# Two-branch attention, gated merge, product-key expert layer and final norm

A Trainium2 kernel in Tile, and a series of changes to it. Each change is traced through the code, then its result is given.

The kernel projects a normalised input, runs two attention branches, merges them through gates, and ends with a product-key expert layer and a final norm. Most matmul operands are split into two rounded parts, and three matmuls per product accumulate in PSUM. `scores` takes the top 16 keys of each half-query with `top16`, and the generator `route` combines both halves into expert numbers and weights, advanced step by step between other work. Most token columns then pass through all experts in blocks, while the remaining tokens gather expert rows by indirect DMA. Pools with few slots per tag hold the data, and the recorded reads and writes of each tile give the waits between engines.

## The inputs

The reference program's inputs, by name, type and shape:

~~~text
x: float32 [1, 512, 2048]
positions: int32 [1, 512]
meta_tokens: float32 [16, 2048]
norm_mix_g: float32 [1, 2048]
w_in: float32 [1, 2048, 8256]
mla_q_norm_g: float32 [1, 512]
mla_w_uq: float32 [1, 512, 1536]
mla_kv_norm_g: float32 [1, 512]
mla_w_uk: float32 [1, 512, 1024]
mla_w_uv: float32 [1, 512, 1024]
w_branch_a: float32 [1, 1024, 2048]
w_branch_b: float32 [1, 1024, 2048]
w_out: float32 [1, 2048, 2048]
norm_ffn_g: float32 [1, 2048]
peer_w_q: float32 [1, 2048, 2048]
peer_sub_keys: float32 [1, 8, 2, 128, 128]
peer_u: float32 [1, 16384, 2048]
peer_v: float32 [1, 16384, 2048]
final_norm_g: float32 [2048]
~~~

## The kernel

This version passes the check below. Parts that the changes do not touch are left out, as marked.

~~~python
import math
from contextlib import ExitStack
import numpy as np
import concourse.bass as bass
import concourse.tile as tile
from concourse import mybir
F32 = mybir.dt.float32
F32R = mybir.dt.float32r
BF16 = mybir.dt.bfloat16
I32 = mybir.dt.int32
U32 = mybir.dt.uint32
AF = mybir.ActivationFunctionType
ALU = mybir.AluOpType
AX = mybir.AxisListType
PSUM = bass.MemoryType.PSUM
DRAM = bass.MemoryType.DRAM
NOSYNC = mybir.DependencyInfo(mybir.DependencyClass.NoSync, mybir.DependencyReason.DATA)
SYNC = mybir.DependencyInfo(mybir.DependencyClass.Sync, mybir.DependencyReason.DATA)
P = 128
D = 2048
KC = D // P
SEQ = 512
META = 16
LEN = SEQ + META
EPS = 1e-6
NEG = -1e30
H = 8
QL = 512
ROPE = 64
NK = 128
NE = NK * NK
TOPK = 16
TA = SEQ - P
NB = 42
RB = P // NB
PB, KB = NB * RB, -(-P // RB)
ND = TA - NB
NT = 3
GRP = 4
TB = 32
NBT = -(-ND // TB)
QM, QS = 3, 5
NG = NK // GRP
STAY = (6, 7)
STEPS = [[(g, q) for q in ((0, 1, 2) if i % 2 == 0 else (3, 4, 5)) for g in (i - 1, i) if 0 <= g < NG] +
         [(i, q) for q in STAY if i < NG] for i in range(NG + 1)]
BLOCKS = [b for step in STEPS for b in step]
assert len(set(BLOCKS)) == len(BLOCKS) == 8 * NG
IN_SPLITS = (512, 512, 64, 1024, 1024, 1024, D, D)
OFFS = np.cumsum((0,) + IN_SPLITS)
CONST = {}
MIXER_CONST = ("tri", "perm", "neg", "qlo", "negrow", "freq", "sign", "halfpi")
def _constants():
    p = np.arange(P)
    cols = {
        "ident": np.eye(P),
        "ones": np.ones((P, P)),
        "tri": (p[:, None] >= p[None, :]),
        "perm": (p[:, None] == (p[None, :] ^ 32)),
        "neg": np.where(p[None, :] <= p[:, None], NEG, 0.0),
        "qlo": np.where(p[None, :] < 64, 1.0, 0.0) * np.ones((P, 1)),
        "negrow": np.full((P, 64), NEG),
        "freq": (10000.0 ** (-((p % 32) / 32.0)))[:, None],
        "sign": np.where(p % 64 < 32, -1.0, 1.0)[:, None],
        "iota": np.arange(TOPK)[None, :] * np.ones((P, 1)),
        "first": np.where(np.arange(TOPK) < 4, 16 * np.arange(TOPK), 48 + 4 * np.arange(TOPK))[None, :] * np.ones((P, 1)),
        "sel": (p[:, None] // RB == np.arange(NB)[None, :]),
        "eps": np.full((P, 1), EPS),
        "halfpi": np.full((P, 1), math.pi / 2),
    }
    out = []
    for part in range(2):
        arrs, o = [], 0
        for k, v in cols.items():
            if (k in MIXER_CONST) == bool(part):
# ... lines 76 to 78 left out
                arrs.append(v)
        out.append(np.ascontiguousarray(np.concatenate(arrs, axis=1)))
    return out
CONST_ARR = _constants()
GAINS = {"mix": (0, 16), "q": (16, 20), "kv": (20, 24), "ffn": (24, 40), "fin": (40, 56)}
FRONT = []
# ... lines 85 to 105 left out
FIDX = {n: i for i, n in enumerate(FRONT)}
def _layout(x, positions, meta_tokens, norm_mix_g, w_in, mla_q_norm_g, mla_w_uq, mla_kv_norm_g,
# ... lines 108 to 113 left out
    def blk(w):
        n = w.shape[0] // P
        return np.ascontiguousarray(w.reshape(n, P, P).transpose(1, 0, 2)).reshape(P, n * P)
    def half(w, hf):
        return blk(w[hf * 1024:(hf + 1) * 1024])
    def tile_of(name, m, hf):
        c = slice(m * P, (m + 1) * P)
        seg = {"cq": 0, "ckv": 1, "sq": 3, "sk": 4, "sv": 5, "ga": 6, "gb": 7}
        if name in seg:
            o = OFFS[seg[name]] + m * P
            return half(w_in[:, o:o + P], hf)
        if name == "kr":
            w = w_in[:, OFFS[2]:OFFS[3]]
            return half(np.concatenate([w, w], axis=1), hf)
        if name in ("uq", "uqr", "uk"):
            if name == "uk":
# ... lines 130 to 166 left out
def _two_pi_pieces(scale):
    out, rest = [], 2.0 * math.pi * scale
    for _ in range(4):
        e = math.frexp(rest)[1]
        q = math.ldexp(math.floor(math.ldexp(rest, 11 - e)), e - 11)
        out.append(q)
        rest -= q
    return out
def body(tc, nc, a, dbg=None):
    V, S, T, G, SP = nc.vector, nc.scalar, nc.tensor, nc.gpsimd, nc.sync
    top = ExitStack()
    cp = top.enter_context(tc.tile_pool(name="const", bufs=1, side="left"))
    wp = top.enter_context(tc.tile_pool(name="weights", bufs=3, side="left"))
    pp = top.enter_context(tc.tile_pool(name="psum", bufs=8, space=PSUM))
    dp = top.enter_context(tc.tile_pool(name="dram", bufs=1, space=DRAM))
    def ps_tile(name="ps"):
        return pp.tile([P, 512], F32, name=name, tag="ps")
    more = {"n": 0, "pool": None, "of": (4, (1,))}
    def raw_half():
        return wp.tile([P, 1024], F32, name="wr", tag="wr", bufs=4)
    def wtile(src, eng=None, parts=False):
# ... lines 188 to 191 left out
        hi = w_.tile([P, 1024], F32R, name="wh", tag="wh")
        lo = w_.tile([P, 1024], F32R, name="wl", tag="wl")
        def load(s):
            SP.dma_start(raw[:, s], src[:, s])
            more["last"] = S.activation(hi[:, s], raw[:, s], AF.Copy)
            more["lo"] = (eng or V).tensor_sub(lo[:, s], raw[:, s], hi[:, s].bitcast(F32))
# ... lines 198 to 201 left out
    def front(name, m=0, hf=0, eng=None, parts=False):
        return wtile(a["front"][FIDX[(name, m, hf)]], eng, parts)
    def mm3(ps, wh, wl, xh, xl, start, stop):
        T.matmul(ps, wl, xh, start=start, stop=False)
        T.matmul(ps, wh, xl, start=False, stop=False)
        T.matmul(ps, wh, xh, start=False, stop=stop)
    def split(hi, lo, src, eng=None):
        S.activation(hi, src, AF.Copy)
        (eng or V).tensor_sub(lo, src, hi.bitcast(F32))
    def dump(name, ap):
        if dbg is not None and name in dbg:
            SP.dma_start(dbg[name], ap)
    def ln_exp(after=None):
        ins = S.preload_act_table_set("natural_log_exp_and_others")
        if after is not None:
            tc.add_manual_dep(ins.ins, after.ins.name, NOSYNC, reason="after the last function of another set")
    ln_exp()
    gn = cp.tile([P, 56], F32, name="gn")
    SP.dma_start(gn, a["gains"])
    csts = [cp.tile([P, CONST_ARR[0].shape[1]], F32, name="cst")]
    def C(k):
        return csts[CONST[k][0]][:, CONST[k][1]:CONST[k][2]]
    def gain(k):
        return gn[:, GAINS[k][0]:GAINS[k][1]]
    ident, ones = C("ident"), C("ones")
    gates = dp.tile([2, KC, P, SEQ], F32, name="gates")
    ht_d = dp.tile([KC, P, SEQ], F32, name="ht_d")
    gwb_d = dp.tile([NB, RB * KB], F32, name="gwb_d")
    eob_d = dp.tile([NB, RB * KB], I32, name="eob_d")
    h_d = dp.tile([NG, P, GRP, ND], F32, name="h_d")
    g_d = dp.tile([NG, P, NBT, GRP, TB], F32, name="g_d")
    def rstd(out, ssq, n, dim, pool, tags=("rs_v", "rs_r", "rs_t"), bufs=None):
        w = n // (2 if n > 512 else 1)
        for c0 in range(0, n, w):
            ps = ps_tile()
            T.matmul(ps[:, :w], ones, ssq[:, c0:c0 + w], start=True, stop=True)
            v = pool.tile([P, 512], F32, name="rs_v", tag=tags[0], bufs=bufs)
            r0 = pool.tile([P, 512], F32, name="rs_r", tag=tags[1], bufs=bufs)
            t = pool.tile([P, 512], F32, name="rs_t", tag=tags[2], bufs=bufs)
# ... lines 241 to 249 left out
    mp = mixer.enter_context(tc.tile_pool(name="mixer", bufs=1, side="left"))
    csts.append(mp.tile([P, CONST_ARR[1].shape[1]], F32, name="cst_m"))
    tri_r = mp.tile([P, P], F32R, name="tri_r")
    ones_r = mp.tile([P, P], F32R, name="ones_r")
    bf = mp.tile([P, 3 * P + 64], BF16, name="bf")
    ident_b, neg_b, qlo_b, negrow_b = bf[:, :P], bf[:, P:2 * P], bf[:1, 2 * P:3 * P], bf[:1, 3 * P:]
    cos_t = mp.tile([P, LEN], F32, name="cos_t")
    sin_t = mp.tile([P, LEN], F32, name="sin_t")
    cqs = mp.tile([P, 4, SEQ], F32, name="cqs")
    ckvs = mp.tile([P, 4, LEN], F32, name="ckvs")
    krs = mp.tile([P, LEN], F32, name="krs")
    yb = mp.tile([P, H, SEQ], F32, name="yb")
    stage = ExitStack()
    xp = stage.enter_context(tc.tile_pool(name="x", bufs=1, side="right"))
    xh = xp.tile([P, KC, LEN], F32R, name="xh")
    xl = xp.tile([P, KC, LEN], F32R, name="xl")
    rx = xp.tile([P, LEN], F32, name="rx")
    ssx = xp.tile([P, LEN], F32, name="ssx")
    QC = [(META, SEQ)]
    KCOLS = [(0, 264), (264, 264)]
    def proj(name, m, cols):
        pss = [ps_tile() for _ in cols]
        for hf in range(2):
            wh, wl = front(name, m, hf)
            for k in range(8):
                kk = hf * 8 + k
                s = slice(k * P, (k + 1) * P)
                for ps, (c0, n) in zip(pss, cols):
                    mm3(ps[:, :n], wh[:, s], wl[:, s], xh[:, kk, c0:c0 + n], xl[:, kk, c0:c0 + n],
                        kk == 0, kk == KC - 1)
        return pss
    first = [ps_tile(), ps_tile()]
    with tc.tile_pool(name="load", bufs=3, side="right") as lp:
        def load_x(c):
            raw = lp.tile([P, LEN], F32, name="raw", bufs=KC)
            SP.dma_start(raw, a["xt"][c])
            more["xh"] = S.activation(xh[:, c], raw, AF.Copy, scale=gain("mix")[:, c:c + 1])
            more["xl"] = V.scalar_tensor_tensor(xl[:, c], raw, gain("mix")[:, c:c + 1], xh[:, c].bitcast(F32),
                                   ALU.mult, ALU.subtract)
            raws.append(raw)
# ... lines 290 to 305 left out
        for c, raw in enumerate(raws):
            sq = S.activation(ssx if c == 0 else raw, raw, AF.Square)
            tc.add_manual_dep(sq.ins, more["xh"].ins.name, NOSYNC, reason="after the parts")
            if c:
                add = V.tensor_add(ssx, ssx, raw)
                tc.add_manual_dep(add.ins, more["xl"].ins.name, NOSYNC, reason="after the parts")
# ... lines 312 to 319 left out
    ap_ = stage.enter_context(tc.tile_pool(name="sba", bufs=1, side="right"))
    def evac(dst, pss, cols):
        for ps, (c0, n) in zip(pss, cols):
            o = c0 - cols[0][0]
            ins = V.tensor_mul(dst[:, o:o + n], ps[:, :n], rx[:, c0:c0 + n])
        return ins
    def lora_sum(raw, n, tag):
        ssq = ap_.tile([P, LEN], F32, name="lssq", tag=tag, bufs=1)[:, :n]
        for m in range(4):
            if m == 0:
                G.tensor_mul(ssq, raw[:, m], raw[:, m])
            else:
                sq = ap_.tile([P, LEN], F32, name="lsq", tag="ex", bufs=1)[:, :n]
                G.tensor_mul(sq, raw[:, m], raw[:, m])
                G.tensor_add(ssq, ssq, sq)
        return ssq
    def lora_norm(raw, ssq, n, gk):
        r = ap_.tile([P, LEN], F32, name="lr", tag="ex", bufs=1)[:, :n]
        rstd(r, ssq, n, QL, ap_, ("spl", "vh", "vl"))
        for m in range(4):
            V.scalar_tensor_tensor(raw[:, m], raw[:, m], gain(gk)[:, m:m + 1], r, ALU.mult, ALU.mult)
# ... lines 341 to 349 left out
    SO = (0, 512, 912, 1184, 1328, 1344)
    SN = (512, 400, 272, 144, 16)
    SJ = (0, 112, 240, 368, 496)
    SG = ((0, (0,)), (512, (1,)), (912, (2, 3, 4)))
    kh = ap_.tile([P, 640], F32R, name="kh")
    kl = ap_.tile([P, 640], F32R, name="kl")
    vr = ap_.tile([P, 640], F32, name="vr")
# ... lines 357 to 361 left out
    def sb_q(h):
        qh = ap_.tile([P, SEQ], F32R, name="qh", bufs=2)
        ql = ap_.tile([P, SEQ], F32R, name="ql", bufs=2)
        qraw = vr[:, :SEQ]
        evac(qraw, proj("sq", h, QC), QC)
        split(qh, ql, qraw)
        qhl[h] = (qh, ql)
    def sb_k(h):
        kraw = ap_.tile([P, 1344], F32, name="kraw", tag="ex")[:, :LEN]
        evac(kraw, proj("sk", h, KCOLS), KCOLS)
        split(kh[:, :LEN], kl[:, :LEN], kraw)
    def sb_v(h):
        evac(vr, proj("sv", h, KCOLS), KCOLS)
    def sb_vt(h):
        vh = ap_.tile([P, 5, P], F32R, name="vh")
        vl = ap_.tile([P, 5, P], F32R, name="vl")
        for t0, n in ((0, 4), (4, 1)):
            ps = ps_tile()
            for j in range(n):
                T.transpose(ps[:, j * P:(j + 1) * P], vr[:, (t0 + j) * P:(t0 + j + 1) * P], ident)
            o = ps[:, :n * P].rearrange("p (j d) -> p j d", d=P)
            split(vh[:, t0:t0 + n], vl[:, t0:t0 + n], o)
        vhl[h] = (vh, vl)
    def sb_z(h):
        qh, ql = qhl.pop(h)
        zs = ap_.tile([P, 1344], F32, name="zs")
        ex = ap_.tile([P, 1344], F32, name="ex")
        sph = ap_.tile([P, 1344], F32R, name="sph")
        spl = ap_.tile([P, 1344], F32R, name="spl")
# ... lines 391 to 410 left out
        rsh = ap_.tile([P, 832], F32R, name="rsh")
        rsl = ap_.tile([P, 832], F32R, name="rsl")
# ... lines 413 to 415 left out
    def sb_c(h):
# ... lines 417 to 433 left out
        ah = ap_.tile([P, 1344], F32R, name="ah", tag="sph")
        al = ap_.tile([P, 1344], F32R, name="al", tag="spl")
        split(ah, al, zs)
        sp_hl[h] = (ah, al)
    def sb_av(h):
        ah, al = sp_hl.pop(h)
        vh, vl = vhl.pop(h)
        ps = ps_tile()
        for t in range(5):
            e = slice(SO[t], SO[t + 1])
            T.matmul(ps[:, SJ[t]:], vl[:, t], ah[:, e], start=(t == 0), stop=False)
            T.matmul(ps[:, SJ[t]:], vh[:, t], al[:, e], start=False, stop=False)
            if t:
                T.matmul(ps[:, SJ[t]:], vh[:, t], ah[:, e], start=False, stop=False)
        T.matmul(ps, vh[:, 0], ah[:, :512], start=False, stop=True)
        S.activation(yb[:, h], ps, AF.Copy)
    gate_todo = [(m, gi) for m in range(KC) for gi in range(2)]
    def gate(n):
        for _ in range(n):
            m, gi = gate_todo.pop(0)
            gt = ap_.tile([P, SEQ], F32, name="gt", bufs=2)
            ev = evac(gt, proj(("ga", "gb")[gi], m, QC), QC)
            S.dma_start(gates[gi, m], gt)
    def rotary():
        pi_ = ap_.tile([P, LEN], I32, name="pi_", tag="zs", bufs=1)
        ang = ap_.tile([P, LEN], F32, name="ang", tag="ex", bufs=1)
        k1 = ap_.tile([P, LEN], F32, name="k1", tag="sph", bufs=1)
        k0 = ap_.tile([P, LEN], F32, name="k0", tag="spl", bufs=1)
# ... lines 462 to 512 left out
    yp = yap.enter_context(tc.tile_pool(name="ya", bufs=1, side="right", reuse_waits="tile"))
    ya = yp.tile([P, H, SEQ], F32, name="ya")
    stage = ExitStack()
    lp = stage.enter_context(tc.tile_pool(name="mla", bufs=1, side="right", reuse_waits="tile"))
    cqh = lp.tile([P, 4, SEQ], F32R, name="cqh")
    cql = lp.tile([P, 4, SEQ], F32R, name="cql")
    ckh = lp.tile([P, 4, LEN], F32R, name="ckh")
    ckl = lp.tile([P, 4, LEN], F32R, name="ckl")
    krh = lp.tile([P, LEN], F32R, name="krh")
    krl = lp.tile([P, LEN], F32R, name="krl")
# ... lines 523 to 525 left out
    def rope(dh, dl, raw, cols):
        for c0, n in cols:
            o = c0 - cols[0][0]
            ps = ps_tile()
            T.matmul(ps[:, :n], C("perm"), raw[:, o:o + n], start=True, stop=True)
            t1 = lp.tile([P, SEQ], F32, name="t1", bufs=1)[:, :n]
            t2 = lp.tile([P, SEQ], F32, name="t2", bufs=1)[:, :n]
            G.tensor_mul(t1, raw[:, o:o + n], cos_t[:, c0:c0 + n])
            V.tensor_mul(t2, ps[:, :n], sin_t[:, c0:c0 + n])
            V.tensor_add(t1, t1, t2)
            split(dh[:, o:o + n], dl[:, o:o + n], t1)
    def values(hf):
        vnh = lp.tile([P, 5, 512], F32R, name="vnh")
        vnl = lp.tile([P, 5, 512], F32R, name="vnl")
# ... lines 540 to 552 left out
    def lora(w, j, xh_, xl_, cols):
        wh, wl = w
        pss = [ps_tile() for _ in cols]
        for k in range(4):
            s = slice(j * 512 + k * P, j * 512 + (k + 1) * P)
            for ps, (c0, n) in zip(pss, cols):
                mm3(ps[:, :n], wh[:, s], wl[:, s], xh_[:, k, c0:c0 + n], xl_[:, k, c0:c0 + n], k == 0, k == 3)
        return pss
    vn, qk, pts = {}, {}, {}
    PO = (0, 144, 416, 816, 1344)
    def mla_r(hf):
        w = front("uqr", hf)
        for j in range(2):
            (ps,) = lora(w, j, cqh, cql, [(0, SEQ)])
            raw = lp.tile([P, SEQ], F32, name="qrr", bufs=2)
            S.activation(raw, ps, AF.Copy)
            qr[2 * hf + j] = raw
    def mla_rope(hp):
        rh = lp.tile([P, SEQ], F32R, name="rh", bufs=2)
        rl = lp.tile([P, SEQ], F32R, name="rl", bufs=2)
        rope(rh, rl, qr[hp], QC)
        qr[hp] = (rh, rl)
    def mla_p(h):
# ... lines 576 to 578 left out
        qnh = lp.tile([P, SEQ], F32R, name="qnh", bufs=2)
        qnl = lp.tile([P, SEQ], F32R, name="qnl", bufs=2)
        knh = lp.tile([P, LEN], F32R, name="knh", bufs=2)
        knl = lp.tile([P, LEN], F32R, name="knl", bufs=2)
# ... lines 583 to 589 left out
    def mla_s(h):
# ... lines 591 to 593 left out
        pt = lp.tile([P, PO[4]], F32, name="pt", bufs=2)
        for i in range(4):
# ... lines 596 to 598 left out
            mx = lp.tile([P, 2], F32, name="mx", bufs=2)
            sm = lp.tile([P, 2], F32, name="sm", bufs=2)
            nb = lp.tile([P, 1], F32, name="nb", bufs=2)
# ... lines 602 to 625 left out
    def mla_y(h):
# ... lines 627 to 630 left out
        for b in (0, 4, 1, 2, 3, None):
            new = None
            if b is not None:
# ... lines 634 to 638 left out
                th = lp.tile([P, SEQ], F32R, name="th", bufs=2)
                tl_ = lp.tile([P, SEQ], F32R, name="tl_", bufs=2)
# ... lines 641 to 651 left out
    def run(*gens):
        gens = list(gens)
        while gens:
            for g in list(gens):
                if next(g, gens) is gens:
                    gens.remove(g)
# ... lines 658 to 677 left out
    sp2 = stage.enter_context(tc.tile_pool(name="branch", bufs=1, side="right"))
    ys = []
    for n, y in (("a", ya), ("b", yb)):
        yh_ = sp2.tile([P, H, SEQ], F32R, name=f"yh_{n}")
        yl_ = sp2.tile([P, H, SEQ], F32R, name=f"yl_{n}")
# ... lines 683 to 687 left out
    bp = merge.enter_context(tc.tile_pool(name="merge", bufs=1, side="left"))
    mgh = bp.tile([P, KC, SEQ], F32R, name="mgh")
    mgl = bp.tile([P, KC, SEQ], F32R, name="mgl")
    for m in range(KC):
        acc = []
        for name, yh_, yl_, gi in (("wa", *ys[0], 0), ("wb", *ys[1], 1)):
            gt = sp2.tile([P, SEQ], F32, name="g2", bufs=4)
# ... lines 695 to 708 left out
    xp_ = top.enter_context(tc.tile_pool(name="natural", bufs=1, side="right"))
    xg = xp_.tile([P, D], F32, name="xg")
    xgb = xp_.tile([P, D], F32, name="xgb")
    hgp = hgs.enter_context(tc.tile_pool(name="hg", bufs=1, side="right"))
    hgh = hgp.tile([P, KC, SEQ], F32R, name="hgh")
    hgl = hgp.tile([P, KC, SEQ], F32R, name="hgl")
    rh_ = hgp.tile([P, SEQ], F32, name="rh_")
    gr_last = hgp.tile([P, 2, P], F32, name="gr_last")
    rcol = hgp.tile([P, 1], F32, name="rcol")
    rcolb = hgp.tile([P, 1], F32, name="rcolb")
    with tc.tile_pool(name="outp", bufs=2, side="right") as op:
        late = []
        def natural(m, gr):
            pt_ = ps_tile()
            for j, (x_, w) in enumerate(((xg, P), (xgb, PB))):
                T.transpose(pt_[:w, j * P:(j + 1) * P], gr[:, j, :w], ident)
                S.activation(x_[:w, m * P:(m + 1) * P], pt_[:w, j * P:(j + 1) * P], AF.Copy)
        for m in range(KC):
            xr = op.tile([P, SEQ], F32, name="xr", bufs=3)
            SP.dma_start(xr, a["xt"][m][:, META:])
            ps = ps_tile()
            for hf in range(2):
                wh, wl = front("wo", m, hf)
# ... lines 732 to 738 left out
            if m == KC - 1:
                sq = op.tile([P, SEQ], F32, name="hsq")
                S.activation(sq, xr, AF.Square)
                V.tensor_add(rh_, rh_, sq)
            S.activation(hgh[:, m], xr, AF.Copy, scale=gm)
            V.scalar_tensor_tensor(hgl[:, m], xr, gm, hgh[:, m].bitcast(F32), ALU.mult, ALU.subtract)
            if m < KC - 1:
                sq = rh_ if m == 0 else op.tile([P, SEQ], F32, name="hsq")
# ... lines 747 to 749 left out
            gr = op.tile([P, 2, P], F32, name="gr") if m < KC - 1 else gr_last
            V.tensor_scalar(gr[:, 0], xr[:, TA:], gm, None, ALU.mult)
            V.tensor_scalar(gr[:, 1, :PB].rearrange("p (t r) -> p t r", r=RB),
                            xr[:, ND:TA, None].to_broadcast([P, NB, RB]), gm, None, ALU.mult)
            late.append((m, gr))
            if m:
# ... lines 756 to 761 left out
    rp = rt.enter_context(tc.tile_pool(name="routes", bufs=1, side="left"))
    act = rp.tile([P, P], F32, name="act")
    gw_all = rp.tile([P, 4, P], F32, name="gw_all")
    eo = rp.tile([P, P], I32, name="eo")
    actb = rp.tile([P, KB], F32, name="actb")
    gwb = rp.tile([P, KB], F32, name="gwb")
    eob = rp.tile([P, KB], I32, name="eob")
    stage = ExitStack()
    rk = stage.enter_context(tc.tile_pool(name="rank", bufs=1, side="right"))
    v1 = rk.tile([P, 4, 16, TOPK], F32, name="v1")
    i1 = rk.tile([P, 4, 16, TOPK], U32, name="i1")
    def top16(vals, idx, src, n):
        wk = rk.tile([P, n], F32, name="wk", tag=f"wk{n}")
        V.max(vals[:, :8], src)
        V.max_index(idx[:, :8], vals[:, :8], src)
        V.match_replace(wk, vals[:, :8], src, -3.0e38)
        V.max(vals[:, 8:], wk)
        V.max_index(idx[:, 8:], vals[:, 8:], wk)
    iota = C("iota")
    sh2 = [P, H, TOPK]
    er = rk.tile([P, P], I32, name="er")
    keys = {}
    def spread_rows():
        b0 = ND - (NT - 1) * P
        nil = rk.tile([NB, RB * KB - P], F32, name="nil")
        V.memset(nil, 0.0)
        V.memset(eob.bitcast(F32), 0.0)
        SP.dma_start(eob_d[:, P:], nil.bitcast(I32))
        SP.dma_start(gwb_d[:, P:], nil)
        SP.dma_start(eob_d[:, :P], er[b0:])
        SP.dma_start(gwb_d[:, :P], gw_all[b0:, NT - 1])
        SP.dma_start(eob[:PB], eob_d.rearrange("t (r k) -> (t r) k", r=RB))
        SP.dma_start(gwb[:PB], gwb_d.rearrange("t (r k) -> (t r) k", r=RB))
    def route(ti, n, pool):
        shp = [P, 2, TOPK, TOPK]
        tv = pool.tile([P, H, TOPK], F32, name="tv", bufs=1)
        ef = keys[ti] = pool.tile([P, 2, H, TOPK], F32, name="ef", bufs=1)
        for h0 in range(0, H, n):
            hs = slice(2 * h0, 2 * (h0 + n))
            vv, ii = (t[:, ti, hs].rearrange("p (h c) k -> p h c k", c=2) for t in (v1, i1))
            i1f = pool.tile([P, 4, 2, TOPK], F32, name="i1f", bufs=1)[:, :n]
            V.tensor_copy(i1f, ii)
            cand = pool.tile([P, 512], F32, name="cand", bufs=1)[:, :n * 112].rearrange("p (h x) -> p h x", x=112)
            for x0, a0, na, nb in ((0, 0, 4, 16), (64, 4, 12, 4)):
                V.tensor_tensor(cand[:, :, x0:x0 + na * nb].rearrange("p h (a b) -> p h a b", b=nb),
                                vv[:, :, 0, a0:a0 + na, None].to_broadcast([P, n, na, nb]),
                                vv[:, :, 1, None, :nb].to_broadcast([P, n, na, nb]), ALU.add)
            step = pool.tile([P, 4, TOPK], F32, name="step", bufs=1)[:, :n]
            V.tensor_copy(step[:, :, :1], i1f[:, :, 0, :1])
            V.tensor_sub(step[:, :, 1:], i1f[:, :, 0, 1:], i1f[:, :, 0, :TOPK - 1])
            yield
            tp = pool.tile([P, 4, TOPK], U32, name="tp", bufs=1)[:, :n]
            for h in range(n):
                top16(tv[:, h0 + h], tp[:, h], cand[:, h], 112)
                yield
            pf, pb = (pool.tile([P, 4, TOPK], F32, name=x, bufs=1)[:, :n] for x in ("pf", "pb"))
            tmp = pool.tile([P, 512], F32, name="tmp", tag="cand", bufs=1)[:, :2 * n * TOPK]
            tmp = tmp.rearrange("p (c h k) -> p c h k", c=2, k=TOPK)
            pu, p12 = tmp[:, 0].bitcast(U32), tmp[:, 1]
            V.tensor_copy(pf, tp)
            V.tensor_scalar(pu, tp, 15, None, ALU.bitwise_and)
            V.tensor_copy(pb, pu)
            V.tensor_scalar(pu, tp, 12, None, ALU.bitwise_and)
            V.tensor_copy(p12, pu)
            V.scalar_tensor_tensor(p12, pf, 64.0, p12, ALU.is_ge, ALU.mult)
            V.tensor_sub(pb, pb, p12)
            yield
            for c, (place, table, op_) in enumerate(((pf, C("first"), ALU.is_ge), (pb, iota, ALU.is_equal))):
                for h in range(0, n, 2):
                    oh = pool.tile([P, 512], F32, name="oh", tag="cand", bufs=1).rearrange("p (h k a) -> p h k a", h=2, k=TOPK)
                    key = step[:, h:h + 2] if c == 0 else i1f[:, h:h + 2, 1]
                    V.tensor_tensor(oh, place[:, h:h + 2, :, None].to_broadcast(shp), table[:, None, None, :].to_broadcast(shp), op_)
                    yield
                    V.tensor_tensor(oh, oh, key[:, :, None, :].to_broadcast(shp), ALU.mult)
                    yield
                    V.reduce_sum(ef[:, c, h0 + h:h0 + h + 2], oh, axis=AX.X)
                    yield
        e_ = pool.tile([P, H, TOPK], F32, name="e_", bufs=1)
        V.scalar_tensor_tensor(e_, ef[:, 0], float(NK), ef[:, 1], ALU.mult, ALU.add)
        ev = e_.rearrange("p h k -> p (h k)")
        if ti == 3:
            V.tensor_copy(eo, ev)
        gw = gw_all[:, ti].rearrange("p (h k) -> p h k", k=TOPK)
        V.tensor_tensor(gw, tv, tv[:, :, :1].to_broadcast(sh2), ALU.subtract)
        S.activation(gw, gw, AF.Exp)
        sm = pool.tile([P, H], F32, name="gsum", bufs=1)
        V.reduce_sum(sm, gw, axis=AX.X)
        V.reciprocal(sm, sm)
        V.tensor_tensor(gw, gw, sm[:, :, None].to_broadcast(sh2), ALU.mult)
        if ti == NT - 1:
            V.tensor_copy(er, ev)
    early = route(3, 2, rk)
    with tc.tile_pool(name="score", bufs=2, side="left") as sp_, \
            tc.tile_pool(name="normed", bufs=8, side="right") as xn:
        raws = []
        def raw_in():
            t = xn.tile([P, ND], F32, name="xn")
            G.dma_start(t, ht_d[len(raws)][:, :ND])
            raws.append(t)
        sk = {}
        def scores(hc, qh, ql):
            ps = ps_tile()
            skh, skl = sk["now"]
            s = slice(hc % 8 * P, (hc % 8 + 1) * P)
            for ti in range(4):
                t = slice(ti * P, (ti + 1) * P)
                mm3(ps[:, t], qh[:, t], ql[:, t], skh[:, s], skl[:, s], True, True)
            sc = sp_.tile([P, 4, NK], F32, name="sc")
            S.activation(sc, ps.rearrange("p (t n) -> p t n", n=NK), AF.Copy)
            for ti in (3, 2, 0, 1):
                top16(v1[:, ti, hc], i1[:, ti, hc], sc[:, ti], NK)
            if hc % 4 == 3:
                for _ in range(10):
                    next(early, None)
        late = []
        wq = {(0, hf): front("wq", 0, hf, G if hf else V) for hf in range(2)}
        for _ in range(8):
            raw_in()
        for hc in range(16):
            ps = ps_tile()
            for hf in range(2):
                wh, wl = wq.pop((hc, hf)) if (hc, hf) in wq else front("wq", hc, hf, G if hf else V)
# ... lines 884 to 889 left out
            qh = sp_.tile([P, SEQ], F32R, name="pqh")
            ql = sp_.tile([P, SEQ], F32R, name="pql")
            qf = sp_.tile([P, SEQ], F32, name="qf")
            if hc == 0:
                for hf in range(2):
                    wq[1, hf] = front("wq", 1, hf)
                for m in range(KC):
                    V.scalar_tensor_tensor(raws[m], raws[m], gain("ffn")[:, m:m + 1], rh_[:, :ND], ALU.mult, ALU.mult)
                    split(hgh[:, m, :ND], hgl[:, m, :ND], raws[m])
                    if len(raws) < KC:
# ... lines 900 to 906 left out
            if hc == 1:
                pt_ = ps_tile()
                rr = sp_.tile([P, 4, NK], F32, name="sc")[:, 0]
                V.tensor_copy(rr[:, :PB].rearrange("p (t r) -> p t r", r=RB), rh_[:, ND:TA, None].to_broadcast([P, NB, RB]))
                T.transpose(pt_[:, :P], rh_[:, TA:], ident)
                T.transpose(pt_[:PB, P:2 * P], rr[:, :PB], ident)
# ... lines 913 to 916 left out
            if hc % 8 == 0:
                wr_ = raw_half()
                skh = sp_.tile([P, 1024], F32R, name="skh", bufs=1)
                skl = sp_.tile([P, 1024], F32R, name="skl", bufs=1)
# ... lines 921 to 924 left out
    vi = rt.enter_context(tc.tile_pool(name="vi", bufs=2, side="left"))
    def hin_tile():
        return vi.tile([P, D], F32, name="hin", tag="hin")[:, :GRP * ND].rearrange("p (j t) -> p j t", t=ND)
    rw = rt.enter_context(tc.tile_pool(name="rows", bufs=2, side="left"))
    up = stage.enter_context(tc.tile_pool(name="up", bufs=2, side="left"))
    gb = {}
    iota_f = raw_half()[:, :P]
    SP.dma_start(iota_f, a["iota"])
    iota_b = gr_last[:, 0].bitcast(BF16).rearrange("p (k t) -> p k t", t=2)
    S.activation(iota_b, iota_f[:, :, None].to_broadcast([P, P, 2]), AF.Copy)
    keys_b = gr_last[:, 1].bitcast(BF16).rearrange("p (c t) -> p c t", c=2)
    more_oh = up.tile([P, 2, P, 2], BF16, name="more_oh", bufs=1)
    ohs = list(rh_.bitcast(BF16).rearrange("p (i c k t) -> p i c k t", i=2, c=2, t=2)[:, i] for i in range(2)) + [more_oh]
    wos = up.tile([P, 2, 2, P, 2], BF16, name="wos", bufs=1)
    last = up.tile([P, 3, P, 2], BF16, name="last", bufs=1)
    last_b = up.tile([P, P], BF16, name="last_b", bufs=1)
    wt = up.tile([P, 2, P], F32, name="wt", bufs=1)
    def after_gelu(ins):
        if "gelu" in more:
            tc.add_manual_dep(ins.ins, more["gelu"].ins.name, NOSYNC, reason="not before its block")
    def gates_of(ti):
        ef = keys[ti]
        ps = ps_tile()
        for j, src in enumerate((ef[:, 0].rearrange("p h k -> p (h k)"), ef[:, 1].rearrange("p h k -> p (h k)"),
                                 gw_all[:, ti])):
            T.transpose(ps[:, j * P:(j + 1) * P], src, ident)
        S.activation(keys_b, ps[:, :2 * P].rearrange("p (c t) -> p c t", c=2), AF.Copy)
        w, rest = ps[:, 2 * P:3 * P], ps[:, 3 * P:]
        V.tensor_copy(last_b, w)
# ... lines 954 to 957 left out
        V.tensor_sub(last_b, rest, wt[:, 1])
        yield
        n = min(P, ND - ti * P)
        bank = None
        for p in range(n // 2 + 2):
            t0 = 2 * p
            if 0 < p <= n // 2:
                for t in range(2):
                    for c in range(2):
                        after_gelu(S.activation(wos[:, (p - 1) % 2, c, :, t], ohs[(p - 1) % 3][:, 0, :, t], AF.Copy,
                                                scale=wt[:, c, t0 - 2 + t:t0 - 1 + t]))
            if p < n // 2:
                V.tensor_tensor(ohs[p % 3], keys_b[:, :, None, t0:t0 + 2].to_broadcast([P, 2, P, 2]),
                                iota_b[:, None].to_broadcast([P, 2, P, 2]), ALU.is_equal)
                V.tensor_tensor(last[:, p % 3], ohs[p % 3][:, 0], last_b[:, None, t0:t0 + 2].to_broadcast([P, P, 2]), ALU.mult)
            yield
            gate_out()
            if p > 1:
                if p % 2 == 0:
                    bank = ps_tile().rearrange("p (k t) -> p k t", t=4)
                for t in range(2):
                    o = (p - 2) % 2 * 2 + t
                    for c, x in enumerate((last[:, (p - 2) % 3, :, t], wos[:, p % 2, 1, :, t], wos[:, p % 2, 0, :, t])):
                        T.matmul(bank[:, :, o], ohs[(p - 2) % 3][:, 1, :, t], x, start=c == 0, stop=c == 2)
                if p % 2 or p == n // 2 + 1:
                    p0 = (p - 2) // 2 * 4
                    banks.append((bank, ti * P + p0, min(4, n - p0)))
    banks = []
    gs = {"sent": 0, "done": 0, "pool": None, "gated": False, "six": None}
    def gate_out(hold=3):
        for _ in range(min(2, len(banks))):
            if banks[0][1] % TB == 0 and len(banks) < hold:
                return
            ps, tok, w = banks.pop(0)
            b, o = tok // TB, tok % TB
            if o == 0:
                gb["now"] = [vi.tile([P, NK // 2, TB], F32, name="gb", tag="gin") for _ in range(2)]
                if ND - tok < TB:
                    for half in gb["now"]:
                        G.memset(half[:, :, ND - tok:], 0.0)
            for hf, half in enumerate(gb["now"]):
                after_gelu(S.activation(half[:, :, o:o + w], ps[:, hf * NK // 2:(hf + 1) * NK // 2, :w], AF.Copy))
                if o + w == TB or tok + w == ND:
                    for q in range(2):
                        g0 = hf * NG // 2 + q * NG // 4
                        G.dma_start(g_d[g0:g0 + NG // 4, :, b].rearrange("g p j t -> p g (j t)"),
                                    half[:, q * NK // 4:(q + 1) * NK // 4].rearrange("p (g j) t -> p g (j t)", j=GRP))
    routed = []
    def routing():
        for ti in (2, 0, 1):
            yield from route(ti, 4, rk)
            routed.append(ti)
            while routed:
                yield
    def gating():
        for _ in range(NT):
            while not routed:
                yield
            g_ = gates_of(routed[0])
            next(g_)
            routed.pop()
            yield
            yield from g_
        while banks:
            gate_out(1)
            yield
        gs["gated"] = True
    for _ in early:
        pass
    steps, gate_steps = routing(), gating()
    NR = P + KB
    todo = [("u", k) for k in range(NR)] + [("v", k) for k in range(NR)]
    NU = NR + 8
    PACE = (2, 14, 60, 124, NK - 0.5), (0, 10, 75, 173.5, NU)
    PACE_V = (0, 64, 488), (0, 19.5, 2 * NR - NU)
    OWN = 170
    yv, yvb = xg, xgb
    rows = {}
    def send():
        n = gs["sent"]
        src, k = todo[n]
        if gs["gated"] and gs["six"] is None:
            gs["six"] = n
        if n < OWN and gs["six"] is not None:
            tag = ("rows", "hin", "gin")[(n - gs["six"]) % 3]
        else:
            tag = ("rows", "hin")[n % 2] if n < OWN else "rows"
        if tag != "rows":
            row = vi.tile([P, D], F32, name="row", tag=tag)
        elif gs["pool"] is not None and n % 3 == 0:
            row = gs["pool"].tile([P, D], F32, name="row", bufs=1)
        else:
            row = rw.tile([P, D], F32, name="row")
        idx = eo[:, k:k + 1] if k < P else eob[:, k - P:k - P + 1]
        G.indirect_dma_start(out=row, out_offset=None, in_=a[src],
                             in_offset=bass.IndirectOffsetOnAxis(ap=idx, axis=0))
        rows[n] = row
        gs["sent"] += 1
    def row_step(mark, lead):
# ... lines 1057 to 1062 left out
        if src == "u":
            ins = V.scalar_tensor_tensor(row, row, 1.0, x, ALU.mult, ALU.mult, accum_out=w)
        elif k in (0, P):
            ins = V.tensor_scalar(y, row, w, None, ALU.mult)
        else:
            ins = V.scalar_tensor_tensor(y, row, w, y, ALU.mult, ALU.add)
        tc.add_manual_dep(ins.ins, mark.ins.name, NOSYNC, reason="keeps the gathers spread")
        gs["done"] += 1
        if src == "u" and k == P - 1:
            S.activation(act, act, AF.Gelu, scale=rcol)
            V.tensor_mul(act, act, gw_all[:, 3])
        if src == "u" and k == NR - 1:
            S.activation(actb[:PB], actb[:PB], AF.Gelu, scale=rcolb[:PB])
            V.tensor_mul(actb[:PB], actb[:PB], gwb[:PB])
    def group_g(g):
        gt = vi.tile([P, D], F32, name="gin", tag="gin")[:, :NBT * GRP * TB]
        gt = gt.rearrange("p (b j t) -> p b j t", j=GRP, t=TB)
        SP.dma_start(gt, g_d[g])
        return gt
    held = {}
    def group_in(g):
        if g not in held:
            ht = hin_tile()
            SP.dma_start(ht, h_d[g])
            held[g] = [ht, group_g(g)]
    def gated(h, g):
        o = ND // TB * TB
        q = h[:, :, :o].rearrange("p j (b t) -> p b j t", t=TB)
        V.tensor_mul(q, q, g[:, :ND // TB])
        if o < ND:
            V.tensor_mul(h[:, :, o:], h[:, :, o:], g[:, NBT - 1, :, :ND - o])
    def rows_due(pos):
        while gs["done"] < np.interp(pos, PACE[0], PACE[1]):
            n = gs["done"]
            row_step(more["lo"], 6 if gs["six"] is not None and gs["six"] + 4 <= n < OWN - 6 else 4 if n < OWN - 4 else 2)
    more["pool"] = stage.enter_context(tc.tile_pool(name="weights_u", bufs=1, side="left"))
    for e in range(NK):
# ... lines 1100 to 1118 left out
        hb = up.tile([P, ND], F32, name="hb")
        more["gelu"] = S.activation(hb, ps[:, :ND], AF.Gelu)
        S.dma_start(h_d[g][:, e % GRP], hb)
        if e == NK - 2:
            gated(*held[0])
            parts = {0: [vi.tile([P, D], F32R, name=x, tag=t)[:, :GRP * ND].rearrange("p (j t) -> p j t", t=ND)
# ... lines 1125 to 1134 left out
    ap2 = fin.enter_context(tc.tile_pool(name="acc", bufs=1, side="right", reuse_waits="tile"))
    vp = fin.enter_context(tc.tile_pool(name="vp", bufs=2, side="left", reuse_waits="tile"))
    more["of"] = 4, (0,)
    more["pool"] = fin.enter_context(tc.tile_pool(name="weights_v", bufs=1, side="left", reuse_waits="tile"))
    acc = ap2.tile([P, KC, SEQ], F32, name="acc")
    def group_split(g):
        parts[g] = [vp.tile([P, GRP, ND], F32R, name=x, bufs=3) for x in ("vah", "val")]
        split(*parts[g], held.pop(g)[0])
    n = 0
    gs["pool"] = vp
    ssf = ap2.tile([P, SEQ], F32, name="ssf")
    rf = ap2.tile([P, SEQ], F32, name="rf")
    def fin_add(c, t0, t1, first):
        t = slice(t0, t1)
        sq = ssf if first else vp.tile([P, SEQ], F32, name="fsq", bufs=1)
        S.activation(sq[:, t], acc[:, c, t], AF.Square)
        if not first:
            V.tensor_add(ssf[:, t], ssf[:, t], sq[:, t])
    def fin_out(t0, t1):
        rstd(rf[:, t0:t1], ssf[:, t0:t1], t1 - t0, D, vp, bufs=1)
        for c0, n in ((0, 1), (1, 2), (3, 3), (6, 3), (9, 3), (12, 2), (14, 1), (15, 1)):
            for c in range(c0, c0 + n):
                V.scalar_tensor_tensor(acc[:, c, t0:t1], acc[:, c, t0:t1], gain("fin")[:, c:c + 1],
                                       rf[:, t0:t1], ALU.mult, ALU.mult)
            SP.dma_start(a["out"][c0:c0 + n, :, t0:t1].rearrange("k p t -> p k t"), acc[:, c0:c0 + n, t0:t1])
    banks_of, begun, done = {}, {STAY[0] * 2 + c for c in range(4)} | set(range(6, 12)), []
    def residual(c, dst, t):
        ld = S.dma_start(dst, ht_d[c][:, t])
        tc.add_manual_dep(ld.ins, more["last"].ins.name, NOSYNC, reason="keeps the loads spread")
    RES = {2: 6, 3: 7, 4: 8, 5: 9, 7: 10, 8: 11}
    at = 0
    for i, step in enumerate(STEPS):
# ... lines 1167 to 1183 left out
        for qi, (g, q8) in enumerate(step):
# ... lines 1185 to 1190 left out
            if qi == 0 and 3 <= i < 9:
                hres = vp.tile([P, ND], F32, name="hres", bufs=1)
# ... lines 1193 to 1233 left out
def kernel(**inputs):
# ... lines 1235 to 1238 left out
    aps = {k: nc.dram_tensor(k, v.shape, mybir.dt.from_np(v.dtype), kind="ExternalInput").ap()
           for k, v in arrays.items()}
    aps["out"] = nc.dram_tensor("out", (KC, P, SEQ), F32, kind="ExternalOutput").ap()
# ... lines 1242 to 1247 left out
~~~

## The check

Each version is built for the chip and then run in the instruction-level simulator with its race detector on. The run must end, and the outputs must be finite and agree with the reference within bounds. A version can fail by a data race (a PSUM bank conflict among them), a semaphore race, a deadlock, NaN or inf, wrong values, a read of memory that it has not written, or a refusal by the build. The simulator fills memory that was never written with NaN and refuses most reads of bytes that still belong to an earlier tile. Tile gives a tile its slot at its first write; tiles of one tag take their slots in the order in which the code first writes them, while other ready work may be reordered; a deadlock over slots is found when the kernel is built.

## Change 1, to the kernel above

~~~diff
--- before.py
+++ after.py
@@ -799,43 +799,27 @@
         for h0 in range(0, H, n):
             hs = slice(2 * h0, 2 * (h0 + n))
             vv, ii = (t[:, ti, hs].rearrange("p (h c) k -> p h c k", c=2) for t in (v1, i1))
-            i1f = pool.tile([P, 4, 2, TOPK], F32, name="i1f", bufs=1)[:, :n]
+            i1f = pool.tile([P, n, 2, TOPK], F32, name="i1f", bufs=1)
             V.tensor_copy(i1f, ii)
-            cand = pool.tile([P, 512], F32, name="cand", bufs=1)[:, :n * 112].rearrange("p (h x) -> p h x", x=112)
-            for x0, a0, na, nb in ((0, 0, 4, 16), (64, 4, 12, 4)):
-                V.tensor_tensor(cand[:, :, x0:x0 + na * nb].rearrange("p h (a b) -> p h a b", b=nb),
-                                vv[:, :, 0, a0:a0 + na, None].to_broadcast([P, n, na, nb]),
-                                vv[:, :, 1, None, :nb].to_broadcast([P, n, na, nb]), ALU.add)
-            step = pool.tile([P, 4, TOPK], F32, name="step", bufs=1)[:, :n]
-            V.tensor_copy(step[:, :, :1], i1f[:, :, 0, :1])
-            V.tensor_sub(step[:, :, 1:], i1f[:, :, 0, 1:], i1f[:, :, 0, :TOPK - 1])
+            cand = pool.tile([P, n, TOPK, TOPK], F32, name="cand", bufs=1)
+            V.tensor_tensor(cand, vv[:, :, 0, :, None].to_broadcast(shp), vv[:, :, 1, None, :].to_broadcast(shp), ALU.add)
             yield
-            tp = pool.tile([P, 4, TOPK], U32, name="tp", bufs=1)[:, :n]
+            tp = pool.tile([P, n, TOPK], U32, name="tp", bufs=1)
             for h in range(n):
-                top16(tv[:, h0 + h], tp[:, h], cand[:, h], 112)
+                top16(tv[:, h0 + h], tp[:, h], cand[:, h].rearrange("p a b -> p (a b)"), 256)
                 yield
-            pf, pb = (pool.tile([P, 4, TOPK], F32, name=x, bufs=1)[:, :n] for x in ("pf", "pb"))
-            tmp = pool.tile([P, 512], F32, name="tmp", tag="cand", bufs=1)[:, :2 * n * TOPK]
-            tmp = tmp.rearrange("p (c h k) -> p c h k", c=2, k=TOPK)
-            pu, p12 = tmp[:, 0].bitcast(U32), tmp[:, 1]
-            V.tensor_copy(pf, tp)
-            V.tensor_scalar(pu, tp, 15, None, ALU.bitwise_and)
-            V.tensor_copy(pb, pu)
-            V.tensor_scalar(pu, tp, 12, None, ALU.bitwise_and)
-            V.tensor_copy(p12, pu)
-            V.scalar_tensor_tensor(p12, pf, 64.0, p12, ALU.is_ge, ALU.mult)
-            V.tensor_sub(pb, pb, p12)
-            yield
-            for c, (place, table, op_) in enumerate(((pf, C("first"), ALU.is_ge), (pb, iota, ALU.is_equal))):
-                for h in range(0, n, 2):
-                    oh = pool.tile([P, 512], F32, name="oh", tag="cand", bufs=1).rearrange("p (h k a) -> p h k a", h=2, k=TOPK)
-                    key = step[:, h:h + 2] if c == 0 else i1f[:, h:h + 2, 1]
-                    V.tensor_tensor(oh, place[:, h:h + 2, :, None].to_broadcast(shp), table[:, None, None, :].to_broadcast(shp), op_)
-                    yield
-                    V.tensor_tensor(oh, oh, key[:, :, None, :].to_broadcast(shp), ALU.mult)
-                    yield
-                    V.reduce_sum(ef[:, c, h0 + h:h0 + h + 2], oh, axis=AX.X)
-                    yield
+            for c, (op_, arg) in enumerate(((ALU.logical_shift_right, 4), (ALU.bitwise_and, 15))):
+                pu = pool.tile([P, n, TOPK], U32, name="pu", bufs=1)
+                pf = pool.tile([P, n, TOPK], F32, name="pf", bufs=1)
+                V.tensor_scalar(pu, tp, arg, None, op_)
+                V.tensor_copy(pf, pu)
+                oh = pool.tile([P, n, TOPK, TOPK], F32, name="oh", tag="cand", bufs=1)
+                V.tensor_tensor(oh, pf[:, :, :, None].to_broadcast(shp), iota[:, None, None, :].to_broadcast(shp), ALU.is_equal)
+                yield
+                V.tensor_tensor(oh, oh, i1f[:, :, c, None, :].to_broadcast(shp), ALU.mult)
+                yield
+                V.reduce_sum(ef[:, c, h0:h0 + n], oh, axis=AX.X)
+                yield
         e_ = pool.tile([P, H, TOPK], F32, name="e_", bufs=1)
         V.scalar_tensor_tensor(e_, ef[:, 0], float(NK), ef[:, 1], ALU.mult, ALU.add)
         ev = e_.rearrange("p h k -> p (h k)")
@@ -871,7 +855,7 @@
             for ti in (3, 2, 0, 1):
                 top16(v1[:, ti, hc], i1[:, ti, hc], sc[:, ti], NK)
             if hc % 4 == 3:
-                for _ in range(10):
+                for _ in range(9):
                     next(early, None)
         late = []
         wq = {(0, hf): front("wq", 0, hf, G if hf else V) for hf in range(2)}
@@ -1005,7 +989,7 @@
     routed = []
     def routing():
         for ti in (2, 0, 1):
-            yield from route(ti, 4, rk)
+            yield from route(ti, 2, rk)
             routed.append(ti)
             while routed:
                 yield
~~~

The change ranks all 256 sums per head, decodes each position by a shift and a mask, calls `route` with two heads per group throughout, and advances `early` nine times per fourth `hc`. Two things are to be checked: whether each batch of nine `next(early, None)` calls reads only `v1` and `i1` entries already written, and whether `shp`, still two heads wide, matches every operand in `route`.

With `n` equal to 2, one pass of `for h0 in range(0, H, n):` yields once after `cand`, twice in the `top16` loop, and three times for each of two values of `c`: 1 + 2 + 6 = 9. All its reads of `v1` and `i1` stand before the first yield and cover `hs`, four `hc` entries. `scores` runs `top16` for its own `hc` before it tests `if hc % 4 == 3:`. Call 1 falls at `hc` 3 and reads entries 0 to 3; calls 10, 19 and 28 fall at `hc` 7, 11 and 15 and read 4 to 7, 8 to 11 and 12 to 15. Each entry is written before its read.

`shp` is `[P, 2, TOPK, TOPK]`, and `route(3, 2, rk)` and `route(ti, 2, rk)` both pass 2. `cand` and `oh` therefore have exactly that shape, and `vv`, `pf` and `i1f` bring two heads and broadcast only axes of size one. `reduce_sum` fills `ef[:, c, h0:h0 + n]`, two heads by 16. Position 16a + b splits into a by the shift of 4 and b by the mask 15.

Verdict: it passes the check.

Result: the version passed the check.

## Change 2, on top of change 1

~~~diff
--- before.py
+++ after.py
@@ -63,7 +63,6 @@
         "freq": (10000.0 ** (-((p % 32) / 32.0)))[:, None],
         "sign": np.where(p % 64 < 32, -1.0, 1.0)[:, None],
         "iota": np.arange(TOPK)[None, :] * np.ones((P, 1)),
-        "first": np.where(np.arange(TOPK) < 4, 16 * np.arange(TOPK), 48 + 4 * np.arange(TOPK))[None, :] * np.ones((P, 1)),
         "sel": (p[:, None] // RB == np.arange(NB)[None, :]),
         "eps": np.full((P, 1), EPS),
         "halfpi": np.full((P, 1), math.pi / 2),
@@ -793,7 +792,7 @@
         SP.dma_start(eob[:PB], eob_d.rearrange("t (r k) -> (t r) k", r=RB))
         SP.dma_start(gwb[:PB], gwb_d.rearrange("t (r k) -> (t r) k", r=RB))
     def route(ti, n, pool):
-        shp = [P, 2, TOPK, TOPK]
+        shp = [P, n, TOPK, TOPK]
         tv = pool.tile([P, H, TOPK], F32, name="tv", bufs=1)
         ef = keys[ti] = pool.tile([P, 2, H, TOPK], F32, name="ef", bufs=1)
         for h0 in range(0, H, n):
@@ -958,11 +957,11 @@
             gate_out()
             if p > 1:
                 if p % 2 == 0:
-                    bank = ps_tile().rearrange("p (k t) -> p k t", t=4)
+                    bank = ps_tile()
                 for t in range(2):
-                    o = (p - 2) % 2 * 2 + t
+                    o = ((p - 2) % 2 * 2 + t) * P
                     for c, x in enumerate((last[:, (p - 2) % 3, :, t], wos[:, p % 2, 1, :, t], wos[:, p % 2, 0, :, t])):
-                        T.matmul(bank[:, :, o], ohs[(p - 2) % 3][:, 1, :, t], x, start=c == 0, stop=c == 2)
+                        T.matmul(bank[:, o:o + P], ohs[(p - 2) % 3][:, 1, :, t], x, start=c == 0, stop=c == 2)
                 if p % 2 or p == n // 2 + 1:
                     p0 = (p - 2) // 2 * 4
                     banks.append((bank, ti * P + p0, min(4, n - p0)))
@@ -980,7 +979,8 @@
                     for half in gb["now"]:
                         G.memset(half[:, :, ND - tok:], 0.0)
             for hf, half in enumerate(gb["now"]):
-                after_gelu(S.activation(half[:, :, o:o + w], ps[:, hf * NK // 2:(hf + 1) * NK // 2, :w], AF.Copy))
+                after_gelu(S.activation(half[:, :, o:o + w].rearrange("p i t -> p t i"),
+                                        ps.rearrange("p (t f i) -> p f t i", t=4, f=2)[:, hf, :w], AF.Copy))
                 if o + w == TB or tok + w == ND:
                     for q in range(2):
                         g0 = hf * NG // 2 + q * NG // 4
@@ -1011,10 +1011,10 @@
     steps, gate_steps = routing(), gating()
     NR = P + KB
     todo = [("u", k) for k in range(NR)] + [("v", k) for k in range(NR)]
-    NU = NR + 8
-    PACE = (2, 14, 60, 124, NK - 0.5), (0, 10, 75, 173.5, NU)
-    PACE_V = (0, 64, 488), (0, 19.5, 2 * NR - NU)
-    OWN = 170
+    NU = NR + 4
+    PACE = (2, 14, 60, 124, NK - 0.5), (0, 10, 72, 169.5, NU)
+    PACE_V = (0, 64, 484), (0, 17, 2 * NR - NU)
+    OWN = 166
     yv, yvb = xg, xgb
     rows = {}
     def send():
~~~

The change drops the `first` constant, sizes `shp` by `n`, gives each token a contiguous 128-column slice of `bank`, and lowers `NU`, `OWN` and points of the pace tables. Two things are to be checked: whether the rearranged `ps` view in `gate_out` delivers each token's values to its place in `half`, and whether rows in `hin` and `gin` slots are consumed before later tiles need those slots.

Each token's three matmuls write `bank[:, o:o + P]` with `o` at 0, 128, 256 or 384. The view `"p (t f i) -> p f t i"` places column 128t + 64f + i at [f, t, i], and `[:, hf, :w]` takes w by 64 values. The destination, rearranged `"p i t -> p t i"`, is also w by 64, so key 64·hf + i of token t lands at `half[:, i, o + t]`. A later token's `start` leaves finished slices standing: the Trainium skill's page "PSUM — Partial Sum Buffer" says that it clears bits, not data.

`vi` and `rw` give two slots per tag. A lead of 6 is used only below `OWN - 6`, 160, with three tags; a lead of 4 only below 162, with at least two tags available. Both sums end at 165, so neither reaches a row with n at or above 166, and those use no `vi` slot. `PACE` asks for 169.5 at position 124, so rows 0 to 165 are consumed before `if e == NK - 2:`, pass 126, makes `parts`.

`route`, in the version it starts from, reads no `C("first")` and always has `n` 2.

Verdict: it passes the check.

Result: the version passed the check.

## Change 3, to the kernel above

~~~diff
--- before.py
+++ after.py
@@ -799,7 +799,7 @@
         for h0 in range(0, H, n):
             hs = slice(2 * h0, 2 * (h0 + n))
             vv, ii = (t[:, ti, hs].rearrange("p (h c) k -> p h c k", c=2) for t in (v1, i1))
-            i1f = pool.tile([P, 4, 2, TOPK], F32, name="i1f", bufs=1)[:, :n]
+            i1f = pool.tile([P, n, 2, TOPK], F32, name="i1f", bufs=1)
             V.tensor_copy(i1f, ii)
             cand = pool.tile([P, 512], F32, name="cand", bufs=1)[:, :n * 112].rearrange("p (h x) -> p h x", x=112)
             for x0, a0, na, nb in ((0, 0, 4, 16), (64, 4, 12, 4)):
@@ -871,7 +871,7 @@
             for ti in (3, 2, 0, 1):
                 top16(v1[:, ti, hc], i1[:, ti, hc], sc[:, ti], NK)
             if hc % 4 == 3:
-                for _ in range(10):
+                for _ in range(9):
                     next(early, None)
         late = []
         wq = {(0, hf): front("wq", 0, hf, G if hf else V) for hf in range(2)}
~~~

The change allocates `i1f` with `n` heads instead of a slice of four, and advances `early` nine times instead of ten after every fourth `hc`. Two things are to be checked: whether the single `i1f` slot holds both the two-head and the four-head tile, and whether every step of `early` left for a later call still finds its inputs written and intact.

`i1f` is requested under one name with `bufs=1`. The tile of `early` is `[P, 2, 2, TOPK]`, 256 bytes per partition; that of `routing` is `[P, 4, 2, TOPK]`, 512 bytes. A tag's slot is sized to its largest tile, so one slot of 512 bytes holds either. `for _ in early:` drains the first user before `steps, gate_steps = routing(), gating()` creates the second, and within a generator the last read of `i1f`, the multiply for `c` 1, is written before the next group's `V.tensor_copy(i1f, ii)`.

A two-head group yields 1 + 2 + 1 + 6 = 10 times, and it reads `v1` and `i1` only before its first yield, at calls 1, 11, 21 and 31. Nine calls per batch put calls 1 to 9 at `hc` 3, 10 to 18 at 7, 19 to 27 at 11 and 28 to 36 at 15. The four reads thus fall at `hc` 3, 7, 11 and 15, each needing entries up to exactly that `hc`. The steps after call 36 run in `for _ in early:`, with `v1`, `i1` and the scratch tiles still in the open pool `rk`.

Verdict: it passes the check.

Result: the version passed the check.

## Change 4, to the kernel above

~~~diff
--- before.py
+++ after.py
@@ -810,7 +810,7 @@
             V.tensor_copy(step[:, :, :1], i1f[:, :, 0, :1])
             V.tensor_sub(step[:, :, 1:], i1f[:, :, 0, 1:], i1f[:, :, 0, :TOPK - 1])
             yield
-            tp = pool.tile([P, 4, TOPK], U32, name="tp", bufs=1)[:, :n]
+            tp = pool.tile([P, n, TOPK], U32, name="tp", bufs=1)
             for h in range(n):
                 top16(tv[:, h0 + h], tp[:, h], cand[:, h], 112)
                 yield
@@ -974,11 +974,11 @@
             gate_out()
             if p > 1:
                 if p % 2 == 0:
-                    bank = ps_tile().rearrange("p (k t) -> p k t", t=4)
+                    bank = ps_tile()
                 for t in range(2):
-                    o = (p - 2) % 2 * 2 + t
+                    o = ((p - 2) % 2 * 2 + t) * P
                     for c, x in enumerate((last[:, (p - 2) % 3, :, t], wos[:, p % 2, 1, :, t], wos[:, p % 2, 0, :, t])):
-                        T.matmul(bank[:, :, o], ohs[(p - 2) % 3][:, 1, :, t], x, start=c == 0, stop=c == 2)
+                        T.matmul(bank[:, o:o + P], ohs[(p - 2) % 3][:, 1, :, t], x, start=c == 0, stop=c == 2)
                 if p % 2 or p == n // 2 + 1:
                     p0 = (p - 2) // 2 * 4
                     banks.append((bank, ti * P + p0, min(4, n - p0)))
@@ -996,7 +996,8 @@
                     for half in gb["now"]:
                         G.memset(half[:, :, ND - tok:], 0.0)
             for hf, half in enumerate(gb["now"]):
-                after_gelu(S.activation(half[:, :, o:o + w], ps[:, hf * NK // 2:(hf + 1) * NK // 2, :w], AF.Copy))
+                after_gelu(S.activation(half[:, :, o:o + w].rearrange("p i t -> p t i"),
+                                        ps.rearrange("p (t f i) -> p f t i", t=4, f=2)[:, hf, :w], AF.Copy))
                 if o + w == TB or tok + w == ND:
                     for q in range(2):
                         g0 = hf * NG // 2 + q * NG // 4
@@ -1027,10 +1028,10 @@
     steps, gate_steps = routing(), gating()
     NR = P + KB
     todo = [("u", k) for k in range(NR)] + [("v", k) for k in range(NR)]
-    NU = NR + 8
-    PACE = (2, 14, 60, 124, NK - 0.5), (0, 10, 75, 173.5, NU)
-    PACE_V = (0, 64, 488), (0, 19.5, 2 * NR - NU)
-    OWN = 170
+    NU = NR + 4
+    PACE = (2, 14, 60, 124, NK - 0.5), (0, 10, 72, 169.5, NU)
+    PACE_V = (0, 64, 484), (0, 17, 2 * NR - NU)
+    OWN = 166
     yv, yvb = xg, xgb
     rows = {}
     def send():
~~~

The change allocates `tp` with `n` heads, gives each token a contiguous 128-column slice of `bank`, reads it back through a rearranged view, and lowers `NU`, `OWN` and points of the pace tables. Two things are to be checked: whether write and read layouts of `bank` agree for every token, including a partial last bank, and whether the new row pacing frees `hin` and `gin` slots before later tiles need them.

Token t of a bank is written to columns 128t to 128t + 127, and `"p (t f i) -> p f t i"` reads key 64·hf + i of token t from column 128t + 64·hf + i into `half[:, i, o + t]`. The last group has `n` = 342 - 256 = 86. Its final pass, `p` 44, is even, opens a bank and writes only columns 0 to 255; `banks.append` stores a width of `min(4, n - p0)` = 86 - 84 = 2, so `[:, hf, :w]` touches just those two tokens. `tp` with `n` heads is filled by `top16` for `h` in `range(n)` before the decode reads it.

`NR` is 171, so `NU` is 175 and all 171 `u` rows lie in the first table. `OWN` is 166: the lead of 6 ends at n 159 and the lead of 4 at n 161, both sums ending at 165, so neither sends a row beyond 164, and rows from 166 on use only the two `rows` slots or `gs["pool"]`. `PACE` passes 166 near position 121.7, where the old table passed the old `OWN` of 170, so every `hin` and `gin` row has its reader ahead of `if e == NK - 2:`, pass 126, where `parts` takes `vi` slots.

Verdict: it passes the check.

Result: the version passed the check.

## Change 5, on top of change 2

~~~diff
--- before.py
+++ after.py
@@ -854,7 +854,7 @@
             for ti in (3, 2, 0, 1):
                 top16(v1[:, ti, hc], i1[:, ti, hc], sc[:, ti], NK)
             if hc % 4 == 3:
-                for _ in range(9):
+                for _ in range(10):
                     next(early, None)
         late = []
         wq = {(0, hf): front("wq", 0, hf, G if hf else V) for hf in range(2)}
~~~

The change advances `early` ten times instead of nine after every fourth `hc`. Two things are to be checked: whether every `v1` and `i1` entry that the tenth `next(early, None)` reaches has been written by `top16` by then, and whether the end of `route`, from `e_` on, is correct at whichever call reaches it.

In the version it starts from, a pass of `for h0 in range(0, H, n):` with `n` 2 yields once after `cand`, twice in the `top16` loop and three times for each `c`: nine yields. The batch at `hc` 3 now makes ten calls. Calls 1 to 9 stop at the nine yields of the group with `h0` 0. Call 10 resumes after the last `reduce_sum`, enters the pass with `h0` 2, sets `hs` to 4:8 and runs `V.tensor_copy(i1f, ii)` over `i1[:, 3, 4:8]`.

By then `scores` has run `top16` for `hc` 0 to 3 only. Entries 4 to 7 of `i1` are first written when `scores` handles those `hc`, later in the code, so the copy reads bytes that an earlier tile left there. No wait can help, because the writer follows the reader. On a chip too, heads 2 and 3 would take leftover bytes as key numbers.

The tail from `e_` on is reached at call 37, at `hc` 15, with all of `tv` and `ef` assigned; further calls return `None`. That place is in order, but the read at call 10 comes long before it.

Verdict: it reads memory that it has not written, or goes out of bounds.

Result: the version read memory that it had not written, or went out of bounds.

~~~text
RuntimeError: Attempt to read data for sbuf tensor i1_10688 (id: 1180) accessed memory that's potentially conflicting with
  - xr_10440 (line 726, 
~~~

## Change 6, on top of change 4

~~~diff
--- before.py
+++ after.py
@@ -799,14 +799,14 @@
         for h0 in range(0, H, n):
             hs = slice(2 * h0, 2 * (h0 + n))
             vv, ii = (t[:, ti, hs].rearrange("p (h c) k -> p h c k", c=2) for t in (v1, i1))
-            i1f = pool.tile([P, 4, 2, TOPK], F32, name="i1f", bufs=1)[:, :n]
+            i1f = pool.tile([P, n, 2, TOPK], F32, name="i1f", bufs=1)
             V.tensor_copy(i1f, ii)
             cand = pool.tile([P, 512], F32, name="cand", bufs=1)[:, :n * 112].rearrange("p (h x) -> p h x", x=112)
             for x0, a0, na, nb in ((0, 0, 4, 16), (64, 4, 12, 4)):
                 V.tensor_tensor(cand[:, :, x0:x0 + na * nb].rearrange("p h (a b) -> p h a b", b=nb),
                                 vv[:, :, 0, a0:a0 + na, None].to_broadcast([P, n, na, nb]),
                                 vv[:, :, 1, None, :nb].to_broadcast([P, n, na, nb]), ALU.add)
-            step = pool.tile([P, 4, TOPK], F32, name="step", bufs=1)[:, :n]
+            step = pool.tile([P, n, TOPK], F32, name="step", bufs=1)
             V.tensor_copy(step[:, :, :1], i1f[:, :, 0, :1])
             V.tensor_sub(step[:, :, 1:], i1f[:, :, 0, 1:], i1f[:, :, 0, :TOPK - 1])
             yield
@@ -814,7 +814,7 @@
             for h in range(n):
                 top16(tv[:, h0 + h], tp[:, h], cand[:, h], 112)
                 yield
-            pf, pb = (pool.tile([P, 4, TOPK], F32, name=x, bufs=1)[:, :n] for x in ("pf", "pb"))
+            pf, pb = (pool.tile([P, n, TOPK], F32, name=x, bufs=1) for x in ("pf", "pb"))
             tmp = pool.tile([P, 512], F32, name="tmp", tag="cand", bufs=1)[:, :2 * n * TOPK]
             tmp = tmp.rearrange("p (c h k) -> p c h k", c=2, k=TOPK)
             pu, p12 = tmp[:, 0].bitcast(U32), tmp[:, 1]
@@ -850,7 +850,7 @@
         V.tensor_tensor(gw, gw, sm[:, :, None].to_broadcast(sh2), ALU.mult)
         if ti == NT - 1:
             V.tensor_copy(er, ev)
-    early = route(3, 2, rk)
+    early = route(3, 4, rk)
     with tc.tile_pool(name="score", bufs=2, side="left") as sp_, \
             tc.tile_pool(name="normed", bufs=8, side="right") as xn:
         raws = []
@@ -871,7 +871,7 @@
             for ti in (3, 2, 0, 1):
                 top16(v1[:, ti, hc], i1[:, ti, hc], sc[:, ti], NK)
             if hc % 4 == 3:
-                for _ in range(10):
+                for _ in range(9):
                     next(early, None)
         late = []
         wq = {(0, hf): front("wq", 0, hf, G if hf else V) for hf in range(2)}
~~~

The change sizes `i1f`, `step`, `pf` and `pb` by `n`, calls `route` for `early` with four heads per group instead of two, and advances it nine times per fourth `hc`. Two things are to be checked: whether `oh` and `shp`, covering two heads, visit all four heads of a group, and whether `early` reads `v1` and `i1` only for `hc` values that `scores` has already handled.

`shp` and `oh` hold two heads, and the loop over them is `for h in range(0, n, 2):`. With `n` 4 it runs for `h` 0 and 2, reads `place[:, h:h + 2]` and fills `ef[:, c, h0 + h:h0 + h + 2]`, so all four heads are visited. `cand` needs 4 × 112 = 448 of its 512 columns. This place holds.

`early = route(3, 4, rk)` makes `hs` for `h0` 0 equal to `slice(0, 8)`, because each head takes two `hc` entries. `V.tensor_copy(i1f, ii)` reads `i1[:, 3, 0:8]` before the first yield, so the first `next(early, None)` performs it. That call stands under `if hc % 4 == 3:` and comes at `hc` 3, when `top16` has written entries 0 to 3 only. Entries 4 to 7 are written by `scores` at `hc` 4 to 7, later in the code.

The copy therefore takes four entries whose bytes still belong to an earlier tile. The number of calls per batch does not matter, since the first one already reads too far; on a chip heads 2 and 3 would receive leftover bytes as indices.

Verdict: it reads memory that it has not written, or goes out of bounds.

Result: the version read memory that it had not written, or went out of bounds.

~~~text
RuntimeError: Attempt to read data for sbuf tensor i1_10688 (id: 1180) accessed memory that's potentially conflicting with
  - xr_10440 (line 727, 
~~~
